# A change to a kernel

A Trainium2 kernel in Tile for eight cores. Each change is traced through the code before it is run; then its result is given, and at the end why.

## The inputs

From the reference program:

~~~python
D_MODEL = 2048
BATCH = 1
SEQ = 256
DEPTH = 2
CHUNK = 64
RET_HEADS = 8
RET_HEAD_DIM = D_MODEL // 16
RET_WIDTH = RET_HEADS * RET_HEAD_DIM
LRU_WIDTH = D_MODEL // 2
LRU_GROUPS = 16
LRU_GROUP_DIM = LRU_WIDTH // LRU_GROUPS
CONV_W = 4
LRU_C = 8.0
MIX_WIDTH = RET_WIDTH + LRU_WIDTH
IN_WIDTH = 4 * RET_WIDTH + 2 * LRU_WIDTH
D_FF = ((8 * D_MODEL // 3 + 255) // 256) * 256
ROPE_BASE = 10000.0
EPS = 1e-6
kernel_name = "hybrid_retention_rglru_swiglu"
_drawn_inputs = setup_float32
def setup_float32(seed: int = 0) -> dict:
    key = jax.random.key(0)
    ks = jax.random.split(key, 20)
    f32 = jnp.float32
    def nrm(k, shape, scale):
        return jax.random.normal(k, shape, f32) * scale
    def gain(k, shape):
        return 1.0 + 0.02 * jax.random.normal(k, shape, f32)
    u = jax.random.uniform(ks[13], (DEPTH, LRU_WIDTH), f32, 0.9, 0.999)
    a0 = u ** (1.0 / LRU_C)
    lam = jnp.log(a0) - jnp.log1p(-a0)
    return {
        "x": nrm(ks[0], (BATCH, SEQ, D_MODEL), 1.0),
        "norm1_g": gain(ks[1], (DEPTH, D_MODEL)),
        "w_in": nrm(ks[2], (DEPTH, D_MODEL, IN_WIDTH), D_MODEL ** -0.5),
        "ret_gn_g": gain(ks[3], (DEPTH, RET_WIDTH)),
        "lru_conv_w": nrm(ks[4], (DEPTH, CONV_W, LRU_WIDTH), CONV_W ** -0.5),
        "lru_conv_b": nrm(ks[5], (DEPTH, LRU_WIDTH), 0.01),
        "lru_wa": nrm(ks[6], (DEPTH, LRU_GROUPS, LRU_GROUP_DIM, LRU_GROUP_DIM), LRU_GROUP_DIM ** -0.5),
        "lru_ba": nrm(ks[7], (DEPTH, LRU_WIDTH), 0.01),
        "lru_wx": nrm(ks[8], (DEPTH, LRU_GROUPS, LRU_GROUP_DIM, LRU_GROUP_DIM), LRU_GROUP_DIM ** -0.5),
        "lru_bx": nrm(ks[9], (DEPTH, LRU_WIDTH), 0.01),
        "lru_lambda": lam,
        "lru_norm_g": gain(ks[10], (DEPTH, LRU_WIDTH)),
        "w_out": nrm(ks[11], (DEPTH, MIX_WIDTH, D_MODEL), MIX_WIDTH ** -0.5),
        "norm2_g": gain(ks[12], (DEPTH, D_MODEL)),
        "ffn_w_gate": nrm(ks[14], (DEPTH, D_MODEL, D_FF), D_MODEL ** -0.5),
        "ffn_w_up": nrm(ks[15], (DEPTH, D_MODEL, D_FF), D_MODEL ** -0.5),
        "ffn_w_down": nrm(ks[16], (DEPTH, D_FF, D_MODEL), D_FF ** -0.5),
        "final_g": gain(ks[17], (D_MODEL,)),
    }
def setup_float32(seed=0):
    import zlib
    import numpy as np
    out = dict(_drawn_inputs(seed))
    spreads = {}
    factors = {'ret_gn_g': 5.821,
     'lru_ba': 21.531,
     'lru_bx': 8.0,
     'lru_norm_g': 3.199,
     'norm2_g': 3.268,
     'final_g': 7.986}
    for name, (base, spread) in spreads.items():
        noise = np.random.default_rng([zlib.crc32(name.encode()), seed]).standard_normal(out[name].shape)
        drawn = base * np.exp(spread * noise) if base else spread * noise
        out[name] = __import__('jax').numpy.asarray(drawn.astype(out[name].dtype))
    for name, factor in factors.items():
        out[name] = (out[name] * factor).astype(out[name].dtype)
    return out
def setup_inputs():
    return {k: jnp.asarray(v).astype(jnp.bfloat16) for k, v in setup_float32(0).items()}
~~~

## The kernel

This version passes the check below. Lines that stand in the diff are not repeated here, as marked.

~~~python
import numpy as np
import concourse.bass as bass
from concourse import mybir
BF = mybir.dt.bfloat16
F32 = mybir.dt.float32
ALU = mybir.AluOpType
ACTF = mybir.ActivationFunctionType
EIGHT = ("core_a", "core_b", "hbm")
EPS = 1e-6
T, TH, D, NS = 256, 128, 2048, 16
FF = 704
def input_shard_spec():
    last2 = (None, EIGHT)
    return {
        "w_out": (None, None, EIGHT),
        "ffn_w_gate": (None, None, EIGHT),
        "ffn_w_up": (None, None, EIGHT),
        "ffn_w_down": (None, EIGHT, None),
        "ret_gn_g": last2,
        "lru_conv_w": (None, None, EIGHT),
        "lru_conv_b": last2,
        "lru_wa": (None, EIGHT, None, None),
        "lru_ba": last2,
        "lru_wx": (None, EIGHT, None, None),
        "lru_bx": last2,
        "lru_lambda": last2,
        "lru_norm_g": last2,
        "norm2_g": last2,
        "final_g": (EIGHT,),
    }
def _tables():
    dk = 128
    inv = 1.0 / (10000.0 ** (np.arange(0, dk, 2, dtype=np.float64) / dk))
    ang = np.arange(T, dtype=np.float64)[None, :] * inv[:, None]
    cos = np.concatenate([np.cos(ang), np.cos(ang)], 0)
    sin = np.concatenate([np.sin(ang), -np.sin(ang)], 0)
    rot = np.stack([cos, sin], 1).astype(np.float32)
    dec = np.zeros((8, 128, 2, 128), np.float64)
    c = np.arange(128)[:, None]
    a = np.arange(128)[None, :]
    for h in range(8):
        lg = np.log1p(-np.exp2(-5.0 - h))
        same = (c // 64) == (a // 64)
        dec[h, :, 0] = np.where(same, np.exp(lg * np.abs(a - c)), np.where(c < a, np.exp(lg * (a - c)), 0.0))
# ... lines 45 to 50 stand in the diff
    rot_np, dec_np, eye_np = _tables()
    rot_d = nc.inline_tensor(rot_np, name="rot_tab")
    dec_d = nc.inline_tensor(dec_np, name="dec_tab")
    eye_d = nc.inline_tensor(eye_np, name="eye_tab")
    x = ins["x"]
    out = outs[0]
    AX = mybir.AxisListType
    def bc(ap, n):
        return ap.unsqueeze(1).to_broadcast([ap.shape[0], n, ap.shape[1]])
    def bcl(ap, n):
        return ap.unsqueeze(2).to_broadcast([ap.shape[0], ap.shape[1], n])
    with (
        tc.sbuf_pool(name="const", bufs=1) as cp,
        tc.sbuf_pool(name="wts", bufs=1) as wp,
        tc.sbuf_pool(name="xch", bufs=1) as xp,
        tc.sbuf_pool(name="work", bufs=1) as sp,
        tc.psum_pool(name="ps", bufs=8) as pp,
    ):
        def psum(shape, dt=F32):
            t = pp.tile([128, 512], F32, name="ps")
            n = int(np.prod(shape[1:]))
            ap = t[:]
            if dt != F32:
                ap = ap.bitcast(dt)
            ap = ap[: shape[0], :n]
            if len(shape) == 3:
                ap = ap.rearrange("p (a b) -> p a b", a=shape[1])
            return ap
        def work(shape, dt, name, bufs=None):
            return sp.tile(shape, dt, name=name, **({"bufs": bufs} if bufs else {}))
        xbuf = [xp.tile([128, 8, 258], BF, name=f"xbuf{h}") for h in range(2)]
        mbuf = [xp.tile([128, 8, 258], BF, name=f"mbuf{h}") for h in range(2)]
        pbuf = [xp.tile([128, 8, TH], BF, name=f"pbuf{h}") for h in range(2)]
        dbuf = [xp.tile([128, 8, 256], BF, name=f"dbuf{h}") for h in range(2)]
        fbuf = [xp.tile([128, 8, 258], BF, name=f"fbuf{h}") for h in range(2)]
        psend = [xp.tile([128, 8, TH], BF, name=f"psend{h}") for h in range(2)]
        dsend = [xp.tile([128, 8, 256], BF, name=f"dsend{h}") for h in range(2)]
        def xT(h, s):
            return xbuf[h][:, s // 2, (s % 2) * TH : (s % 2 + 1) * TH]
        SYNC = mybir.DependencyInfo(mybir.DependencyClass.Sync, mybir.DependencyReason.DATA)
        stream = []
        DEPTH = 4
        def load(out_ap, in_ap):
            i = SP.dma_start(out=out_ap, in_=in_ap)
            if len(stream) >= DEPTH:
                tc.add_manual_dep(i.ins, stream[-DEPTH].name, SYNC, reason="pace")
            stream.append(i.ins)
        xv = x[0].rearrange("(h p) d -> p h d", p=128)
        xt = [fbuf[h][:].rearrange("p r f -> p (r f)")[:, 0:D] for h in range(2)]
        junk = [dbuf[h][:].rearrange("p r f -> p (r f)") for h in range(2)]
        for q in range(2):
            load(xt[0][:, q * 1024 : (q + 1) * 1024], xv[:, 0, q * 1024 : (q + 1) * 1024])
        eye = cp.tile([128, 128], F32, name="eye")
        A.dma_start(out=eye[:], in_=eye_d[:, :])
        pid = SP.partition_id()
        pidg = G.partition_id()
        pidv = V.partition_id()
        pida = A.partition_id()
        wcol = [SP.snap((pid >> 2).with_bounds(min_val=0, max_val=1) * 3072 + j * 1024 + ((pid + j) & 3) * 256) for j in range(3)]
        pslot = [V.snap(((pidv + j) & 3) * 2) for j in range(3)]
# ... lines 111 to 154 stand in the diff
        nrow = 0
        def prow(nm, n, ap):
            nonlocal nrow
            G.dma_start(out=prm[nrow : nrow + n], in_=ap)
            rows[nm] = nrow
            nrow += n
        prow("g1", 16, ins["norm1_g"][0].rearrange("(s p) -> s p", p=128))
        prow("cw", 8, ins["lru_conv_w"].rearrange("l j p -> (l j) p"))
        prow("cb", 2, ins["lru_conv_b"][:, :])
        prow("lam", 2, ins["lru_lambda"][:, :])
        prow("ba", 2, ins["lru_ba"][:, :])
        prow("bx", 2, ins["lru_bx"][:, :])
        prow("ng", 2, ins["lru_norm_g"][:, :])
        prow("gn", 2, ins["ret_gn_g"][:, :])
        prow("n2", 4, ins["norm2_g"].rearrange("l (c p) -> (l c) p", c=2))
        prow("n1", 2, ins["norm1_g"][1, bass.ds(pidg * 256, 256)].rearrange("(c p) -> c p", c=2))
        wax = cp.tile([128, 2, 2, 128], BF, name="wax")
        V.memset(wax[:], 0.0)
        for j, nm in enumerate(("lru_wa", "lru_wx")):
            for g in range(2):
                G.dma_start(
                    out=wax[g * 64 : (g + 1) * 64, :, j, g * 64 : (g + 1) * 64],
                    in_=ins[nm][:, g].rearrange("l i j -> i l j"),
                )
        rot = cp.tile([128, 2, T], F32, name="rot")
        G.dma_start(out=rot[:], in_=rot_d[:, :, :])
        dec = cp.tile([128, 2, 128], F32, name="dec")
        G.dma_start(out=dec[:], in_=dec_d[bass.ds(pidg * 128, 128)])
        xo = cp.tile([128, 2, 256], BF, name="xo")
# ... lines 184 to 194 stand in the diff
        V.memset(ones[:], 1.0)
        onec = cp.tile([128, 1], BF, name="onec")
        V.memset(onec[:], 1.0)
        for h in range(2):
            G.memset(psend[h][:], 0.0)
        pcol = cp.tile([128, NR], F32, name="pcol")
        pt_ = psum([128, NR], BF)
        PE.transpose(pt_, prm[0:NR], eyeb[0:NR, 0:NR])
        V.tensor_copy(pcol[:], pt_)
        def col(nm, i=0, n=1):
            r = rows[nm] + i
            return pcol[:, r : r + n]
        lf = cp.tile([128, 2], F32, name="lf")
        l1 = cp.tile([128, 2], F32, name="l1")
        ca = cp.tile([128, 2], F32, name="ca")
        cpos = cp.tile([128, 2], F32, name="cpos")
        c2a = cp.tile([128, 2], F32, name="c2a")
        A.activation(lf[:], col("lam", 0, 2), ACTF.Abs)
        A.activation(l1[:], lf[:], ACTF.Exp, scale=-1.0)
        A.activation(lf[:], l1[:], ACTF.Ln, bias=1.0)
        V.tensor_scalar(l1[:], col("lam", 0, 2), -1.0, 0.0, ALU.mult, ALU.max)
        V.tensor_tensor(l1[:], l1[:], lf[:], ALU.add)
        V.tensor_scalar(ca[:], l1[:], -4.0, None, ALU.mult)
        V.tensor_scalar(cpos[:], l1[:], 4.0, None, ALU.mult)
        V.tensor_scalar(c2a[:], l1[:], -8.0, None, ALU.mult)
        hb_ = cp.tile([128, 4], F32, name="hb_")
        V.tensor_scalar(hb_[:], col("ba", 0, 4), 0.5, None, ALU.mult)
        hgn = cp.tile([128, 2], F32, name="hgn")
        V.tensor_scalar(hgn[:], col("gn", 0, 2), 0.5, None, ALU.mult)
        hng = cp.tile([128, 2], F32, name="hng")
        V.tensor_scalar(hng[:], col("ng", 0, 2), 0.25, None, ALU.mult)
        cwd = cp.tile([128, 2, 4, 128], BF, name="cwd")
        for l in range(2):
            for j in range(4):
# ... lines 229 to 242 stand in the diff
            p = psum([128, 128])
# ... lines 244 to 267 stand in the diff
                p = psum([128, 4, 128], BF)
                for i in range(4):
                    s = q * 4 + i
                    PE.transpose(p[:, i], xt[h][:, s * 128 : (s + 1) * 128], eyeb[:])
                o = xbuf[h][:, q * 2 : q * 2 + 2, 0:256].rearrange("p r (c t) -> p r c t", c=2)
                V.tensor_tensor(
                    o, p.rearrange("p (r c) t -> p r c t", c=2),
                    col("g1", q * 4, 4).rearrange("p (r c) -> p r c", c=2).unsqueeze(3).to_broadcast([128, 2, 2, TH]),
                    ALU.mult,
                )
            r = work([128, TH], F32, "rst", bufs=4)
            row_bcast(r[:], rc[:])
            rst[h] = r
        xres = [xo[:, h] for h in range(2)]
        nsem = 28
        shared = [t[:] for t in (*xbuf, *mbuf, *pbuf, *dbuf, *fbuf)]
        with tc.collective(replica_groups=[list(range(8))], shared_outs=shared, sems=nsem) as cc:
            sem_it = iter(cc.sems)
            def send(dst, src):
                sem = next(sem_it)
                inc = cc.remote_dma_broadcast_einops(dst, src, remote_sem=sem, repeat="R p f -> S p R f")
                cc.wait_inc(sem, inc, acquire=[dst])
            def send_a2a(dst, src):
                sem = next(sem_it)
                inc = cc.remote_dma_broadcast_einops(dst, src, remote_sem=sem, rearrange="R P S F -> S P R F")
                cc.wait_inc(sem, inc, acquire=[dst])
            xin = [work([128, 3 + T], BF, f"xin{l}") for l in range(2)]
            for l in range(2):
                G.memset(xin[l][:, 0:3], 0.0)
# ... lines 297 to 521 stand in the diff
                ov = out[0, h * TH : (h + 1) * TH].rearrange("p (r f) -> p r f", r=8)
                SP.dma_start(out=ov[:, 0:4], in_=ot[:, 0:4])
# ... lines 524 to 548 stand in the diff
~~~

## The check

Each version is built for the chip and then run in the instruction-level simulator with its race detector on. The run must end, and the outputs must be finite and agree with the reference within bounds. A version can fail by a data race, a semaphore race, a deadlock, NaN or inf, wrong values, a read of memory that it has not written, or a refusal by the build. The simulator fills memory that was never written with NaN and refuses most reads of bytes that still belong to an earlier tile. Tile gives a tile its slot at its first write; tiles of one tag take their slots in the order in which the code first writes them, while other ready work may be reordered; a deadlock over slots is found when the kernel is built.

## Change 1, to the kernel above

~~~diff
--- before.py
+++ after.py
@@ -45,6 +45,49 @@
         dec[h, :, 1] = np.exp(lg * (a + 128 - c))
     dec *= dk ** -0.5
     return rot, dec.astype(np.float32).reshape(1024, 2, 128), np.eye(128, dtype=np.float32)
+class Order:
+    def __init__(self, warm):
+        self.now = 0.0
+        self.at = {}
+        self.chains = []
+        self.warm = warm
+    def fire(self, ev, dt=0.0):
+        self.at[ev] = self.now + dt
+    def spawn(self, gen, dt=0.0):
+        self.chains.append([self.now + dt, gen])
+    def _wake(self, c):
+        return self.at.get(c[0], 1e9) if isinstance(c[0], str) else c[0]
+    def due(self):
+        while True:
+            ready = [c for c in self.chains if self._wake(c) <= self.now]
+            if not ready:
+                return
+            c = min(ready, key=self._wake)
+            try:
+                y = next(c[1])
+                c[0] = y if isinstance(y, str) else max(self._wake(c), self.now) + y
+            except StopIteration:
+                self.chains.remove(c)
+    def until(self, ev):
+        self.due()
+        while self.at.get(ev, 1e9) > self.now:
+            t = min([self.at.get(ev, 1e9)] + [self._wake(c) for c in self.chains])
+            assert t < 1e8, ev
+            self.idle(t)
+            self.due()
+    def idle(self, t):
+        while t - self.now > 1.5:
+            self.warm()
+            self.now += 1.0
+        self.now = t
+    def run(self, gen):
+        for dt in gen:
+            self.now += dt
+            self.due()
+    def drain(self):
+        while self.chains:
+            self.idle(max(self.now, min(self._wake(c) for c in self.chains)))
+            self.due()
 def kernel(tc, ins, outs):
     nc = tc.nc
     V, A, G, PE, SP = nc.vector, nc.scalar, nc.gpsimd, nc.tensor, nc.sync
@@ -111,44 +154,38 @@
         rsl = {}
         for nm, e, p in (("v", V, pidv), ("g", G, pidg), ("a", A, pida)):
             rsl[nm] = [e.snap(((p >> 1) + (4 - j)) & 3) for j in range(3)]
+        win = [wp.tile([128, NS, 256], BF, name=f"win{j}") for j in range(3)]
+        wout = wp.tile([128, NS, 256], BF, name="wout")
+        ta = wp.tile([128, NS, 768], BF, name="wgu_a")
+        tu = wp.tile([128, NS, 256], BF, name="wgu_u")
+        tg = wp.tile([128, NS, 384], BF, name="wgu_g")
+        FOFF = [0, 128, 320, 448, 576, 256]
+        wdn = [wp.tile([128 if k < 5 else 64, D], BF, name=f"wdn{k}") for k in range(6)]
+        S4 = [slice(s0, s0 + 4) for s0 in range(0, 16, 4)]
         def load_win(l, j):
             W = ins["w_in"][l].rearrange("(s p) c -> p s c", p=128)
-            t = wp.tile([128, NS, 256], BF, name=f"win{j}")
-            for s0 in range(0, 16, 4):
-                load(t[:, s0 : s0 + 4], W[:, s0 : s0 + 4, bass.ds(wcol[j], 256)])
-            return t
+            for sl in S4:
+                load(win[j][:, sl], W[:, sl, bass.ds(wcol[j], 256)])
         def load_wout(l):
-            t = wp.tile([128, NS, 256], BF, name="wout")
             W = ins["w_out"][l].rearrange("(s p) c -> p s c", p=128)
-            for s0 in range(0, 16, 4):
-                load(t[:, s0 : s0 + 4], W[:, s0 : s0 + 4])
-            return t
-        def load_gu(l):
-            ta = wp.tile([128, NS, 768], BF, name="wgu_a")
-            tu = wp.tile([128, NS, 256], BF, name="wgu_u")
-            tg = wp.tile([128, NS, 384], BF, name="wgu_g")
+            for sl in S4:
+                load(wout[:, sl], W[:, sl])
+        def load_gu(l, part):
             Wg = ins["ffn_w_gate"][l].rearrange("(s p) c -> p s c", p=128)
             Wu = ins["ffn_w_up"][l].rearrange("(s p) c -> p s c", p=128)
-            for s0 in range(0, 16, 4):
-                sl = slice(s0, s0 + 4)
-                load(ta[:, sl, 0:320], Wg[:, sl, 0:320])
-                load(tu[:, sl], Wu[:, sl, 0:256])
-            for s0 in range(0, 16, 4):
-                sl = slice(s0, s0 + 4)
-                load(tg[:, sl], Wg[:, sl, 320:704])
-                load(ta[:, sl, 320:768], Wu[:, sl, 256:704])
-            return ta, tu, tg
-        FOFF = [0, 128, 320, 448, 576, 256]
+            for sl in S4:
+                if part == 0:
+                    load(ta[:, sl, 0:320], Wg[:, sl, 0:320])
+                    load(tu[:, sl], Wu[:, sl, 0:256])
+                else:
+                    load(tg[:, sl], Wg[:, sl, 320:704])
+                    load(ta[:, sl, 320:768], Wu[:, sl, 256:704])
         def load_dn(l):
             W = ins["ffn_w_down"][l]
-            res = []
-            for k in range(6):
-                n = 128 if k < 5 else 64
-                t = wp.tile([n, D], BF, name=f"wdn{k}")
-                for q in range(2):
-                    load(t[:, q * 1024 : (q + 1) * 1024], W[FOFF[k] : FOFF[k] + n, q * 1024 : (q + 1) * 1024])
-                res.append(t)
-            return res
+            for q in range(2):
+                for k in range(6):
+                    n = 128 if k < 5 else 64
+                    load(wdn[k][:, q * 1024 : (q + 1) * 1024], W[FOFF[k] : FOFF[k] + n, q * 1024 : (q + 1) * 1024])
         NR = 42
         prm = cp.tile([NR, 128], BF, name="prm")
         rows = {}
@@ -184,11 +221,15 @@
         G.dma_start(out=xo[:], in_=xv[:, :, bass.ds(pidg * 256, 256)])
         fg = cp.tile([128, 256], BF, name="fg")
         G.dma_start(out=fg[:], in_=ins["final_g"][:].partition_broadcast(128))
-        win = [None, None]
-        win[0] = [load_win(0, 0)]
+        load_win(0, 0)
         for q in range(2):
             load(xt[1][:, q * 1024 : (q + 1) * 1024], xv[:, 1, q * 1024 : (q + 1) * 1024])
-        win[0] += [load_win(0, j) for j in (1, 2)]
+        load_win(0, 1)
+        load_win(0, 2)
+        load_wout(0)
+        load_gu(0, 0)
+        load_gu(0, 1)
+        load_dn(0)
         eyeb = cp.tile([128, 128], BF, name="eyeb")
         V.tensor_copy(eyeb[:], eye[:])
         ones = cp.tile([128, 128], F32, name="ones")
@@ -229,14 +270,7 @@
                 G.tensor_scalar(cwd[:, l, j], eye[:], col("cw", l * 4 + j), None, ALU.mult)
         I32 = mybir.dt.int32
         def rsqrt_col(dst, src):
-            xh = work([128, 1], F32, "nr_x", bufs=2)
-            y = work([128, 1], F32, "nr_y", bufs=2)
-            t = work([128, 1], F32, "nr_t", bufs=2)
-            V.tensor_scalar(y[:].bitcast(I32), src.bitcast(I32), -0.5, float(0x5F3759DF), ALU.mult, ALU.add)
-            V.tensor_scalar(xh[:], src, -0.5, None, ALU.mult)
-            for i in range(3):
-                V.tensor_scalar(t[:], y[:], y[:], xh[:], ALU.mult, ALU.mult)
-                V.scalar_tensor_tensor(dst if i == 2 else y[:], t[:], 1.5, y[:], ALU.add, ALU.mult)
+            G.tensor_scalar(dst, src, EPS, -0.5, ALU.add, ALU.pow)
         def row_bcast(dst, c):
             dg = work([128, 128], F32, "dg", bufs=2)
             V.tensor_scalar(dg[:], eye[:], c, None, ALU.mult)
@@ -244,24 +278,29 @@
             PE.matmul(p, ones[:], dg[:], start=True, stop=True)
             A.copy(dst, p)
         rst = [None, None]
-        def rstd_of(buf, n, row=True):
+        def rstd_chain(buf, h, ev):
             ss = work([128, 1], F32, "ss", bufs=2)
             rc = work([128, 1], F32, "rc", bufs=4)
             V.tensor_reduce(ss[:], buf[:, :, 256:258], AX.XY, ALU.add)
-            V.tensor_scalar(ss[:], ss[:], 1.0 / n, EPS, ALU.mult, ALU.add)
+            yield 0.3
             rsqrt_col(rc[:], ss[:])
-            if not row:
-                return rc
+            yield 0.7
+            dg = work([128, 128], F32, "dg", bufs=2)
+            V.tensor_scalar(dg[:], eye[:], rc[:], None, ALU.mult)
+            yield 0.35
+            p = psum([128, 128])
+            PE.matmul(p, ones[:], dg[:], start=True, stop=True)
+            yield 0.4
             r = work([128, TH], F32, "rst", bufs=4)
-            row_bcast(r[:], rc[:])
-            return r
+            A.copy(r[:], p)
+            rst[h] = r
+            sch.fire(ev, 0.3)
         def hilo(dst, src):
             V.tensor_copy(dst[:, 0:1], src)
             V.tensor_tensor(dst[:, 1:2], src, dst[:, 0:1], ALU.subtract)
         def load_x0(h):
             ss = work([128, 1], F32, "ss", bufs=2)
-            A.activation(junk[h], xt[h], ACTF.Square, accum_out=ss[:])
-            V.tensor_scalar(ss[:], ss[:], 1.0 / D, EPS, ALU.mult, ALU.add)
+            A.activation(junk[h], xt[h], ACTF.Square, scale=D**-0.5, accum_out=ss[:])
             rc = work([128, 1], F32, "rc", bufs=4)
             rsqrt_col(rc[:], ss[:])
             for q in range(4):
@@ -297,225 +336,324 @@
             kT = [None, None]
             vS = [None, None]
             hst = [None, None]
+            MM = 0.068
+            wtile = pp.tile([128, 512], F32, name="ps")
+            def warm():
+                for _ in range(8):
+                    PE.matmul(wtile[:, 0:128], eyeb[:], eyeb[:], start=True, stop=True)
+            sch = Order(warm)
             def stage_in(l, h):
                 if l > 0:
-                    rst[h] = rstd_of(xbuf[h], D)
-                rb = rst[h][:]
+                    sch.spawn(rstd_chain(xbuf[h], h, f"r{l}{h}"))
+                else:
+                    sch.fire(f"r{l}{h}")
                 for j in range(3):
                     p = psum([128, 2, TH])
                     for e in range(2):
                         for s in range(NS):
                             PE.matmul(
-                                p[:, e], win[l][j][:, s, e * 128 : (e + 1) * 128], xT(h, s), start=s == 0, stop=s == NS - 1
+                                p[:, e], win[j][:, s, e * 128 : (e + 1) * 128], xT(h, s), start=s == 0, stop=s == NS - 1
                             )
-                    V.tensor_tensor(psend[h][:, bass.ds(pslot[j], 2)], p, bc(rb, 2), ALU.mult)
-                send_a2a(pbuf[h][:], psend[h][:])
-            def stage_mix(l, h):
-                rv_, rg_, ra_ = rsl["v"], rsl["g"], rsl["a"]
-                pb = pbuf[h]
-                def slot(r, half, j):
-                    return pb[:, bass.ds(r[j] + half * 4, 1)].squeeze(1)
-                pay = work([128, 258], BF, "mpay", bufs=2)
+                            if s % 4 == 3:
+                                yield 4 * MM
+                    sch.spawn(in_evac(l, h, j, p), 0.25)
+            def in_evac(l, h, j, p):
+                yield f"r{l}{h}"
+                V.tensor_tensor(psend[h][:, bass.ds(pslot[j], 2)], p, bc(rst[h][:], 2), ALU.mult)
+                yield 0.45
+                if j == 2:
+                    send_a2a(pbuf[h][:], psend[h][:])
+                    sch.fire(f"p{l}{h}", 1.9)
+                    pay = work([128, 258], BF, "mpay", bufs=2)
+                    sh = {}
+                    sch.spawn(lru_chain(l, h, pay, sh))
+                    sch.spawn(ret_chain(l, h, pay, sh))
+            rv_, rg_, ra_ = rsl["v"], rsl["g"], rsl["a"]
+            def slot(h, r, half, j):
+                return pbuf[h][:, bass.ds(r[j] + half * 4, 1)].squeeze(1)
+            def mix_done(l, h, pay, sh):
+                sh["n"] = sh.get("n", 0) + 1
+                if sh["n"] == 2:
+                    send(mbuf[h][:], pay[:])
+                    sch.fire(f"m{l}{h}", 2.1)
+            def lru_chain(l, h, pay, sh):
+                yield f"p{l}{h}"
                 o0 = h * TH
-                V.tensor_copy(xin[l][:, 3 + o0 : 3 + o0 + TH], slot(rv_, 1, 1))
+                V.tensor_copy(xin[l][:, 3 + o0 : 3 + o0 + TH], slot(h, rv_, 1, 1))
+                ys = work([128, TH], F32, "ys", bufs=2)
+                G.tensor_copy(ys[:], slot(h, rg_, 1, 2))
+                yield 0.25
                 pc = psum([128, TH])
                 for j in range(4):
                     PE.matmul(pc, cwd[:, l, j], xin[l][:, o0 + j : o0 + j + TH], start=j == 0, stop=j == 3)
+                yield 0.45
                 xcb = work([128, TH], BF, "xcb", bufs=2)
                 A.activation(xcb[:], pc, ACTF.Identity, bias=col("cb", l))
+                yield 0.4
                 pg = psum([128, 2, TH])
                 for j in range(2):
                     PE.matmul(pg[:, j], wax[:, l, j], xcb[:], start=True, stop=True)
+                u = work([128, TH], F32, "u", bufs=2)
+                A.activation(u[:], ys[:], ACTF.Square)
+                yield 0.35
                 th = work([128, 2, TH], F32, "th", bufs=2)
                 A.activation(th[:, 0], pg[:, 0], ACTF.Tanh, bias=hb_[:, l : l + 1], scale=0.5)
+                A.activation(th[:, 1], pg[:, 1], ACTF.Tanh, bias=hb_[:, 2 + l : 3 + l], scale=0.5)
+                G.tensor_scalar(u[:], u[:], 0.044715, 1.0, ALU.mult, ALU.add)
+                G.tensor_tensor(u[:], u[:], ys[:], ALU.mult)
+                yield 0.45
                 av = work([128, TH], F32, "av")
-                a2 = work([128, TH], F32, "a2")
+                z = work([128, TH], F32, "a2")
                 tl = work([128, TH], F32, "tl")
-                A.activation(a2[:], th[:, 0], ACTF.Exp, bias=c2a[:, l : l + 1], scale=c2a[:, l : l + 1])
+                A.activation(z[:], th[:, 0], ACTF.Exp, bias=c2a[:, l : l + 1], scale=c2a[:, l : l + 1])
                 A.activation(tl[:], th[:, 0], ACTF.Tanh, bias=cpos[:, l : l + 1], scale=cpos[:, l : l + 1])
                 A.activation(av[:], th[:, 0], ACTF.Exp, bias=ca[:, l : l + 1], scale=ca[:, l : l + 1])
-                A.activation(th[:, 1], pg[:, 1], ACTF.Tanh, bias=hb_[:, 2 + l : 3 + l], scale=0.5)
-                qk = work([128, 2, TH], BF, "qk", bufs=3)
-                for i, (E, r) in enumerate(((V, rv_), (G, rg_))):
-                    ra = work([128, TH], F32, f"ra{i}")
-                    rb_ = work([128, TH], F32, f"rb{i}")
-                    qs = slot(r, 0, i)
-                    E.tensor_tensor(ra[:], qs, rot[:, 0, o0 : o0 + TH], ALU.mult)
-                    E.tensor_tensor(rb_[0:64], qs[64:128], rot[64:128, 1, o0 : o0 + TH], ALU.mult)
-                    E.tensor_tensor(rb_[64:128], qs[0:64], rot[0:64, 1, o0 : o0 + TH], ALU.mult)
-                    E.tensor_tensor(qk[:, i], ra[:], rb_[:], ALU.add)
-                kT[h] = qk
-                z = a2
-                V.scalar_tensor_tensor(z[:], a2[:], 1.0, tl[:], ALU.add, ALU.mult)
+                A.activation(u[:], u[:], ACTF.Tanh, scale=0.7978845608028654)
                 gx = work([128, TH], F32, "gx")
                 G.tensor_scalar(gx[:], th[:, 1], 1.0, None, ALU.add)
                 G.tensor_tensor(gx[:], gx[:], xcb[:], ALU.mult)
+                yield 1.0
+                V.scalar_tensor_tensor(z[:], z[:], 1.0, tl[:], ALU.add, ALU.mult)
+                yield 0.33
                 G.tensor_tensor(gx[:], gx[:], z[:], ALU.mult)
+                G.tensor_scalar(u[:], u[:], 1.0, None, ALU.add)
+                G.tensor_tensor(u[:], u[:], ys[:], ALU.mult)
                 y_ = work([128, TH], F32, "sq_y")
                 t_ = work([128, TH], F32, "sq_t")
                 V.tensor_scalar(y_[:].bitcast(I32), z[:].bitcast(I32), -0.5, float(0x5F3759DF), ALU.mult, ALU.add)
+                yield 0.3
                 for _ in range(2):
                     V.tensor_tensor(t_[:], y_[:], y_[:], ALU.mult)
+                    yield 0.33
                     V.scalar_tensor_tensor(t_[:], t_[:], -0.5, z[:], ALU.mult, ALU.mult)
+                    yield 0.33
                     V.scalar_tensor_tensor(y_[:], t_[:], 1.5, y_[:], ALU.add, ALU.mult)
+                    yield 0.33
                 V.tensor_tensor(gx[:], gx[:], y_[:], ALU.mult)
+                yield 0.33
                 hs = work([128, TH], F32, "hs", bufs=2)
                 init = 0.0 if h == 0 else hst[0][:, TH - 1 : TH]
                 V.tensor_tensor_scan(hs[:], av[:], gx[:], init, ALU.mult, ALU.add)
                 hst[h] = hs
-                ys = work([128, TH], F32, "ys")
-                G.tensor_copy(ys[:], slot(rg_, 1, 2))
-                u = work([128, TH], F32, "u", bufs=2)
-                A.activation(u[:], ys[:], ACTF.Square)
-                G.tensor_scalar(u[:], u[:], 0.044715, 1.0, ALU.mult, ALU.add)
-                G.tensor_tensor(u[:], u[:], ys[:], ALU.mult)
-                A.activation(u[:], u[:], ACTF.Tanh, scale=0.7978845608028654)
-                G.tensor_scalar(u[:], u[:], 1.0, None, ALU.add)
-                G.tensor_tensor(u[:], u[:], ys[:], ALU.mult)
+                yield 0.45
                 yy = work([128, TH], F32, "yy")
                 V.tensor_tensor(yy[:], u[:], hs[:], ALU.mult)
+                yield 0.33
                 sq = work([128, TH], BF, "sqm")
-                A.activation(sq[:], yy[:], ACTF.Square, scale=0.25)
+                A.activation(sq[:], yy[:], ACTF.Square, scale=0.25 / 32.0)
                 V.tensor_scalar(pay[:, TH : 2 * TH], yy[:], hng[:, l : l + 1], None, ALU.mult)
+                yield 0.45
                 pq = psum([128, 1])
                 PE.matmul(pq, sq[:], onec[:], start=True, stop=True)
+                yield 0.25
                 hilo(pay[:, 256:258], pq)
+                yield 0.4
+                mix_done(l, h, pay, sh)
+            def ret_chain(l, h, pay, sh):
+                yield f"p{l}{h}"
+                o0 = h * TH
+                qk = work([128, 2, TH], BF, "qk", bufs=3)
+                tmp = []
+                for i, (E, r) in enumerate(((V, rv_), (G, rg_))):
+                    ra = work([128, TH], F32, f"ra{i}")
+                    rb_ = work([128, TH], F32, f"rb{i}")
+                    qs = slot(h, r, 0, i)
+                    E.tensor_tensor(ra[:], qs, rot[:, 0, o0 : o0 + TH], ALU.mult)
+                    E.tensor_tensor(rb_[0:64], qs[64:128], rot[64:128, 1, o0 : o0 + TH], ALU.mult)
+                    E.tensor_tensor(rb_[64:128], qs[0:64], rot[0:64, 1, o0 : o0 + TH], ALU.mult)
+                    tmp.append((E, ra, rb_))
+                vf = work([128, TH], BF, "vf")
+                A.copy(vf[:], slot(h, ra_, 0, 2))
+                gf = work([128, TH], F32, "gf")
+                A.copy(gf[:], slot(h, ra_, 1, 0))
+                yield 0.35
                 pv = psum([128, 128], BF)
-                vf = work([128, TH], BF, "vf")
-                A.copy(vf[:], slot(ra_, 0, 2))
                 PE.transpose(pv, vf[:], eyeb[:])
+                tg = work([128, TH], F32, "tg", bufs=2)
+                A.activation(tg[:], gf[:], ACTF.Tanh, scale=0.5)
+                yield 0.4
                 v = work([128, 128], BF, "v", bufs=3)
                 A.copy(v[:], pv)
                 vS[h] = v
-                gf = work([128, TH], F32, "gf")
-                G.tensor_copy(gf[:], slot(rg_, 1, 0))
-                tg = work([128, TH], F32, "tg")
-                A.activation(tg[:], gf[:], ACTF.Tanh, scale=0.5)
-                G.tensor_scalar(tg[:], tg[:], 1.0, None, ALU.add)
-                G.tensor_tensor(tg[:], tg[:], gf[:], ALU.mult)
+                for i, (E, ra, rb_) in enumerate(tmp):
+                    E.tensor_tensor(qk[:, i], ra[:], rb_[:], ALU.add)
+                kT[h] = qk
+                yield 1.2
                 nk = h + 1
                 psc = psum([128, nk, TH])
                 PE.matmul(psc[:, 0], qk[:, 1], qk[:, 0], start=True, stop=True)
                 if h == 1:
                     PE.matmul(psc[:, 1], kT[0][:, 1], qk[:, 0], start=True, stop=True)
+                G.tensor_scalar(tg[:], tg[:], 1.0, None, ALU.add)
+                G.tensor_tensor(tg[:], tg[:], gf[:], ALU.mult)
+                yield 0.3
                 sc = work([128, 2, TH], BF, "sc")
                 V.tensor_tensor(sc[:, 0:nk], psc, dec[:, 0:nk], ALU.mult)
+                yield 0.5
                 po = psum([128, 128])
                 PE.matmul(po, sc[:, 0], v[:], start=True, stop=h == 0)
                 if h == 1:
                     PE.matmul(po, sc[:, 1], vS[0][:], start=False, stop=True)
+                yield 0.3
                 bs = work([128, 6], F32, "bs")
                 mv = work([128, 2], F32, "mv")
                 V.bn_stats(bs[:], po)
+                yield 0.33
                 V.bn_aggr(mv[:], bs[:])
+                yield 0.3
                 rv = work([128, 1], F32, "rv", bufs=2)
-                V.tensor_scalar(mv[:, 1:2], mv[:, 1:2], EPS, None, ALU.add)
                 rsqrt_col(rv[:], mv[:, 1:2])
+                yield 0.7
                 on = work([128, 128], BF, "on")
                 V.tensor_scalar(on[:], po, mv[:, 0:1], rv[:], ALU.subtract, ALU.mult)
+                yield 0.5
                 pt = psum([128, 128], BF)
                 PE.transpose(pt, on[:], eyeb[:])
+                yield 0.3
                 V.scalar_tensor_tensor(pay[:, 0:TH], pt, hgn[:, l : l + 1], tg[:], ALU.mult, ALU.mult)
-                send(mbuf[h][:], pay[:])
-            def x_send(h, xn, gcols):
+                yield 0.4
+                mix_done(l, h, pay, sh)
+            def x_chain(h, xn, gcols, ev):
                 pay = work([128, 258], BF, "xpay", bufs=2)
                 ss = work([128, 1], F32, "xss", bufs=2)
                 jk = work([128, 256], F32, "xjk")
-                A.activation(jk[:], xn[:], ACTF.Square, accum_out=ss[:])
-                hilo(pay[:, 256:258], ss[:])
+                ps_ = []
                 for c in range(2):
                     p = psum([128, 128])
                     PE.transpose(p, xn[:, c * 128 : (c + 1) * 128], eye[:])
-                    g = gcols[:, c : c + 1]
-                    if c == 0:
-                        A.activation(pay[:, 0:128], p, ACTF.Copy, scale=g)
-                    else:
-                        V.tensor_scalar(pay[:, 128:256], p, g, None, ALU.mult)
+                    ps_.append(p)
+                A.activation(jk[:], xn[:], ACTF.Square, scale=D**-0.5, accum_out=ss[:])
+                yield 0.5
+                V.tensor_scalar(pay[:, 0:128], ps_[0], gcols[:, 0:1], None, ALU.mult)
+                A.activation(pay[:, 128:256], ps_[1], ACTF.Copy, scale=gcols[:, 1:2])
+                hilo(pay[:, 256:258], ss[:])
+                yield 0.6
                 send(xbuf[h][:], pay[:])
-            def stage_wo(l, h, wo):
+                sch.fire(ev, 2.1)
+            def stage_wo(l, h):
+                sch.spawn(wo_col(l, h))
                 p = psum([128, 2, 256])
                 for part in (1, 0):
                     for rr in range(8):
                         PE.matmul(
-                            p[:, part], mbuf[h][:, rr, part * TH : (part + 1) * TH], wo[:, part * 8 + rr],
+                            p[:, part], mbuf[h][:, rr, part * TH : (part + 1) * TH], wout[:, part * 8 + rr],
                             start=rr == 0, stop=rr == 7,
                         )
-                rc = rstd_of(mbuf[h], 1024, row=False)
+                        yield 2 * MM
+                sch.spawn(wo_evac(l, h, p), 0.25)
+            rcol = [None, None]
+            def wo_col(l, h):
+                ss = work([128, 1], F32, "ss", bufs=2)
+                V.tensor_reduce(ss[:], mbuf[h][:, :, 256:258], AX.XY, ALU.add)
+                yield 0.3
+                rc = work([128, 1], F32, "rc", bufs=4)
+                rsqrt_col(rc[:], ss[:])
+                rcol[h] = rc
+            def wo_evac(l, h, p):
                 t = work([128, 256], F32, "wot")
-                V.scalar_tensor_tensor(t[:], p[:, 1], rc[:], xres[h], ALU.mult, ALU.add)
+                V.scalar_tensor_tensor(t[:], p[:, 1], rcol[h][:], xres[h], ALU.mult, ALU.add)
+                yield 0.45
                 xn = work([128, 256], F32, f"xres{h}", bufs=2)
                 V.tensor_tensor(xn[:], p[:, 0], t[:], ALU.add)
                 xres[h] = xn[:]
-                x_send(h, xn, col("n2", l * 2, 2))
+                yield 0.45
+                yield from x_chain(h, xn, col("n2", l * 2, 2), f"y{l}{h}")
             hh = [[None] * 3, [None] * 3]
-            def stage_gu(l, h, wgu, gi):
-                ta, tu, tg = wgu
+            def stage_gu(l, h, gi):
                 if gi == 0:
-                    rst[h] = rstd_of(xbuf[h], D)
-                rb = rst[h][:]
+                    sch.spawn(rstd_chain(xbuf[h], h, f"s{l}{h}"))
                 nt = 2 if gi < 2 else 1
                 p = psum([128, 4, TH])
-                def mm(i, wt, c):
+                p2 = psum([128, TH]) if gi == 1 else None
+                def mm(o, wt, c):
                     for s in range(NS):
-                        PE.matmul(p[:, i], wt[:, s, c : c + 128], xT(h, s), start=s == 0, stop=s == NS - 1)
+                        PE.matmul(o, wt[:, s, c : c + 128], xT(h, s), start=s == 0, stop=s == NS - 1)
+                        if s % 4 == 3:
+                            yield 4 * MM
                 for t in range(nt):
                     if gi == 0:
-                        mm(t, ta, t * 128)
-                        mm(nt + t, tu, t * 128)
+                        yield from mm(p[:, t], ta, t * 128)
+                        yield from mm(p[:, nt + t], tu, t * 128)
                     else:
-                        mm(t, tg, ((gi - 1) * 2 + t) * 128)
-                        mm(nt + t, ta, 384 + ((gi - 1) * 2 + t) * 128)
-                if gi == 2:
-                    mm(2, ta, 256)
-                gs = work([128, 2, TH], BF, "gs", bufs=2)
-                th = work([128, 2, TH], BF, "gth", bufs=2)
-                us = work([128, 2, TH], BF, "us", bufs=2)
+                        yield from mm(p[:, t], tg, ((gi - 1) * 2 + t) * 128)
+                        yield from mm(p[:, nt + t], ta, 384 + ((gi - 1) * 2 + t) * 128)
                 hv = work([128, 2, TH], BF, f"hh{gi}", bufs=2)
                 hh[h][gi] = hv
-                V.tensor_tensor(gs[:, 0:nt], p[:, 0:nt], bc(rb, nt), ALU.mult)
-                V.tensor_tensor(us[:, 0:nt], p[:, nt : 2 * nt], bc(rb, nt), ALU.mult)
-                if gi == 2:
-                    V.tensor_tensor(gs[0:64, 1], p[0:64, 2], rb[0:64], ALU.mult)
-                    V.tensor_tensor(us[0:64, 1], p[64:128, 2], rb[64:128], ALU.mult)
-                def glu(ap):
-                    A.activation(th[ap], gs[ap], ACTF.Tanh, scale=0.5)
-                    V.scalar_tensor_tensor(gs[ap], th[ap], 1.0, gs[ap], ALU.add, ALU.mult)
-                    V.tensor_tensor(hv[ap], gs[ap], us[ap], ALU.mult)
-                if gi < 2:
-                    glu((slice(0, 128), slice(0, 2)))
-                else:
-                    glu((slice(0, 128), 0))
-                    glu((slice(0, 64), 1))
-            def stage_dn(l, h, wdn):
-                hs = [hh[h][0][:, 0], hh[h][0][:, 1], hh[h][1][:, 0], hh[h][1][:, 1], hh[h][2][:, 0], hh[h][2][0:64, 1]]
+                full = slice(0, 128)
+                sch.spawn(glu(l, h, gi, p[:, 0:nt], p[:, nt : 2 * nt], hv, (full, slice(0, nt)), None), 0.25)
+                if gi == 1:
+                    yield from mm(p2, ta, 256)
+                    hq = work([64, TH], BF, "hhq", bufs=2)
+                    hh[h].append(hq) if len(hh[h]) < 4 else hh[h].__setitem__(3, hq)
+                    sch.spawn(glu(l, h, 3, p2[0:64], p2[64:128], hq, slice(0, 64), 64), 0.25)
+            def glu(l, h, gi, pg, pu, hv, ap, n):
+                yield f"s{l}{h}"
+                rb = rst[h][:]
+                sh = [128, 2, TH] if n is None else [64, TH]
+                sfx = "" if n is None else "q"
+                gs = work(sh, BF, "gs" + sfx, bufs=2)
+                th = work(sh, BF, "gth" + sfx, bufs=2)
+                us = work(sh, BF, "us" + sfx, bufs=2)
+                nt = pg.shape[1]
+                V.tensor_tensor(gs[ap], pg, bc(rb, nt) if n is None else rb[0:64], ALU.mult)
+                yield 0.45
+                A.activation(th[ap], gs[ap], ACTF.Tanh, scale=0.5)
+                V.tensor_tensor(us[ap], pu, bc(rb, nt) if n is None else rb[64:128], ALU.mult)
+                yield 0.5
+                V.scalar_tensor_tensor(gs[ap], th[ap], 1.0, gs[ap], ALU.add, ALU.mult)
+                yield 0.4
+                V.tensor_tensor(hv[ap], gs[ap], us[ap], ALU.mult)
+                sch.fire(f"h{l}{h}{gi}", 0.4)
+            def stage_dn(l, h):
+                hs = [hh[h][0][:, 0], hh[h][0][:, 1], hh[h][1][:, 0], hh[h][1][:, 1], hh[h][2][:, 0], hh[h][3][:]]
                 for n in range(4):
                     p = psum([128, 512])
-                    for k in range(6):
-                        PE.matmul(p, hs[k], wdn[k][:, n * 512 : (n + 1) * 512], start=k == 0, stop=k == 5)
-                    o = dsend[h][:, 2 * n : 2 * n + 2].rearrange("p r f -> p (r f)")
-                    A.activation(o[:, 0:256], p[:, 0:256], ACTF.Copy, scale=0.5)
-                    V.tensor_scalar(o[:, 256:512], p[:, 256:512], 0.5, None, ALU.mult)
-                send_a2a(dbuf[h][:], dsend[h][:])
-            def stage_sum(l, h):
+                    for i, k in enumerate((0, 1, 2, 3, 5, 4)):
+                        PE.matmul(p, hs[k], wdn[k][:, n * 512 : (n + 1) * 512], start=i == 0, stop=i == 5)
+                        yield 4 * MM
+                    sch.spawn(dn_evac(l, h, n, p), 0.25)
+            def dn_evac(l, h, n, p):
+                o = dsend[h][:, 2 * n : 2 * n + 2].rearrange("p r f -> p (r f)")
+                A.activation(o[:, 0:256], p[:, 0:256], ACTF.Copy, scale=0.5)
+                V.tensor_scalar(o[:, 256:512], p[:, 256:512], 0.5, None, ALU.mult)
+                yield 0.5
+                if n == 3:
+                    send_a2a(dbuf[h][:], dsend[h][:])
+                    sch.fire(f"d{l}{h}", 2.6)
+                    sch.spawn(sum_chain(l, h))
+            def sum_chain(l, h):
+                yield f"d{l}{h}"
                 p = psum([128, 256])
                 for rr in range(8):
                     PE.matmul(p, eyeb[:], dbuf[h][:, rr], start=rr == 0, stop=rr == 7)
+                sch.now += 8 * 2 * MM
+                yield 1.3
                 if l == 0:
                     xn = work([128, 256], F32, f"xres{h}", bufs=2)
                     V.tensor_tensor(xn[:], p, xres[h], ALU.add)
                     xres[h] = xn[:]
-                    x_send(h, xn, col("n1", 0, 2))
+                    yield 0.5
+                    yield from x_chain(h, xn, col("n1", 0, 2), f"x{l + 1}{h}")
                     return
                 xn = work([128, 256], F32, "xfin", bufs=2)
                 V.tensor_tensor(xn[:], p, xres[h], ALU.add)
+                yield 0.5
                 pay = work([128, 258], BF, "fpay", bufs=2)
                 jk = work([128, 256], F32, "xjk")
                 fss = work([128, 1], F32, "xss", bufs=2)
-                A.activation(jk[:], xn[:], ACTF.Square, accum_out=fss[:])
+                A.activation(jk[:], xn[:], ACTF.Square, scale=D**-0.5, accum_out=fss[:])
                 V.tensor_tensor(pay[:, 0:256], xn[:], fg[:], ALU.mult)
+                yield 0.45
                 hilo(pay[:, 256:258], fss[:])
+                yield 0.4
                 send(fbuf[h][:], pay[:])
-                fs = rstd_of(fbuf[h], D, row=False)
+                yield 2.1
+                ss = work([128, 1], F32, "ss", bufs=2)
+                fs = work([128, 1], F32, "rc", bufs=4)
+                V.tensor_reduce(ss[:], fbuf[h][:, :, 256:258], AX.XY, ALU.add)
+                yield 0.3
+                rsqrt_col(fs[:], ss[:])
+                yield 0.7
                 ot = work([128, 8, 256], BF, "ot")
                 V.tensor_scalar(ot[:, 0:4], fbuf[h][:, 0:4, 0:256], fs[:], None, ALU.mult)
                 A.activation(ot[:, 4:8], fbuf[h][:, 4:8, 0:256], ACTF.Copy, scale=fs[:])
@@ -524,25 +662,36 @@
                 A.dma_start(out=ov[:, 4:8], in_=ot[:, 4:8])
             load_x0(0)
             load_x0(1)
-            for l in range(2):
-                wo = load_wout(l)
-                wgu = load_gu(l)
-                wdn = load_dn(l)
-                stage_in(l, 0)
-                stage_mix(l, 0)
-                stage_in(l, 1)
-                if l == 0:
-                    win[1] = [load_win(1, j) for j in range(3)]
-                stage_wo(l, 0, wo)
-                stage_mix(l, 1)
-                stage_gu(l, 0, wgu, 0)
-                stage_wo(l, 1, wo)
-                stage_gu(l, 0, wgu, 1)
-                stage_gu(l, 0, wgu, 2)
-                stage_dn(l, 0, wdn)
-                stage_gu(l, 1, wgu, 0)
-                stage_sum(l, 0)
-                stage_gu(l, 1, wgu, 1)
-                stage_gu(l, 1, wgu, 2)
-                stage_dn(l, 1, wdn)
-                stage_sum(l, 1)
+            plan = [
+                ("in", 0, 0), ("in", 0, 1), ("wo", 0, 0), ("gu", 0, 0, 0), ("wo", 0, 1), ("gu", 0, 0, 1), ("gu", 0, 0, 2),
+                ("dn", 0, 0), ("gu", 0, 1, 0), ("gu", 0, 1, 2), ("in", 1, 0), ("gu", 0, 1, 1), ("dn", 0, 1), ("wo", 1, 0),
+                ("gu", 1, 0, 0), ("in", 1, 1), ("gu", 1, 0, 1), ("gu", 1, 0, 2), ("dn", 1, 0), ("wo", 1, 1),
+                ("gu", 1, 1, 0), ("gu", 1, 1, 1), ("gu", 1, 1, 2), ("dn", 1, 1),
+            ]
+            fn = {"in": stage_in, "wo": stage_wo, "gu": stage_gu, "dn": stage_dn}
+            sch.fire("x00")
+            sch.fire("x01", 6.0)
+            with tc.manual_schedule(engines={mybir.EngineType.PE}):
+                done = set()
+                for st in plan:
+                    nm, l, h = st[:3]
+                    for ev in {"in": ["x"], "wo": ["m"], "gu": ["y"], "dn": ["h"]}[nm]:
+                        if ev == "h":
+                            for gi in (0, 1, 2, 3):
+                                sch.until(f"h{l}{h}{gi}")
+                        else:
+                            sch.until(f"{ev}{l}{h}")
+                    sch.run(fn[nm](*st[1:]))
+                    if l == 0:
+                        done.add(st)
+                        if st == ("in", 0, 1):
+                            for j in range(3):
+                                load_win(1, j)
+                        if st == ("wo", 0, 1):
+                            load_wout(1)
+                        if st == ("gu", 0, 1, 1):
+                            load_gu(1, 0)
+                            load_gu(1, 1)
+                        if st == ("dn", 0, 1):
+                            load_dn(1)
+                sch.drain()
~~~

### Trace

1. The diff, hunk by hunk.
- `Order`: a trace-time scheduler of generators; `idle` calls `warm()`.
- Weight tiles `win`, `wout`, `ta`, `tu`, `tg`, `wdn` are allocated once and reloaded in place.
- All layer-0 weight loads are issued at the start on SP.
- `rsqrt_col` becomes one GpSimd `tensor_scalar` with `ALU.add, ALU.pow`.
- `rstd_chain` replaces `rstd_of`; the 1/n moves into the `Square` scale.
- `wtile` takes tag `ps` (8 banks); `warm` writes it. The stages become generators.
- `plan` runs under `tc.manual_schedule(engines={PE})`, with layer-1 reloads in between.

2. Scales. `Square` with `scale=D**-0.5` gives x²/2048, and `0.25/32` gives (0.25y)²/1024. `rsqrt_col` adds `EPS`, which also covers the removed add on `mv[:, 1:2]`. The arithmetic agrees with the old lines.

3. `G.tensor_scalar(dst, src, EPS, -0.5, ALU.add, ALU.pow)`. All sources (`ss`, `mv`) and destinations are fp32 SBUF, so GpSimd touches no PSUM. On whether GpSimd accepts `pow`, the Trainium skill does not say. This is the first new instruction traced, in `load_x0(0)`, and stays open as a possible refusal.

4. Events at trace time. `until` asserts `t < 1e8`. Each awaited event has a producer:
- `x00` and `x01` are fired directly; `x1h` comes from `sum_chain(0,h)`.
- `m` comes from `mix_done`, `y` from `wo_evac`.
- `h{l}{h}3` comes from the `gi == 1` glu; `("gu",0,1,1)` precedes `("dn",0,1)`.
Does `wo_evac` find `rcol[h]` unset? `wo_col` finishes about 0.44 after spawn; `wo_evac` is spawned after 16 × 0.136 = 2.2. It is set by then.

5. Semaphores. Per (l,h): a2a on `pbuf`, send on `mbuf`, send on `xbuf`, a2a on `dbuf`, then `xbuf` or `fbuf`. That is 5 × 4 = 20 of `nsem = 28`, each used once.

6. Reloads. `load_win(1,j)` is traced after `("in",0,1)`, `load_wout(1)` after `("wo",0,1)`, `load_gu(1,·)` after `("gu",0,1,1)`, `load_dn(1)` after `("dn",0,1)`. Each is the last layer-0 reader. Each first layer-1 reader comes later in `plan`. The local `tg` in `ret_chain` shadows only there.

7. `wtile`. Its first write is the first `warm`. `("in",0,0)` ends at 24 × 0.272/… : 8 yields per j, 3 j, 0.272 each = 6.53, past `x01` at 6.0. `("in",0,1)` ends at 13.06. `until("m00")` idles; `warm` fires only for gaps above 1.5, as after a send (2.1). Later warms keep it live, so 7 banks remain for the rest. It is never read, and only PE writes it.

8. PSUM slots, `gu` group 0. Under a fixed PE order, a new tile's first write needs a release that does not depend on a later PE instruction. In `stage_gu(gi=0)`, `p` is held until `glu`, which needs `rst`. The `rst` matmul is traced inside the writes of `p`. It needs a second bank while `p` is open. Live then: `wtile`, `p`, and a few chain tiles of the other half (`po`, `pt`, `pc`, `pg`); well under 8. In `stage_in(l=1)` the `rst` matmul falls at the end of j=0. No cycle over banks shows in these places.

9. Interleaved accumulation. A chain's matmul with `start=True` lands between the matmuls of an open group. The Trainium skill, PSUM — Partial Sum Buffer, states that `first_mm` clears bits only in the output's own bank. Each `psum()` is a full `[128, 512]` tile, so another tile's start leaves the group alone. Within `p`, group e=0 ends before e=1 starts.

10. Tags with one slot across the two halves. Do chains of h=0 and h=1 overlap? For layer 0: `p00` fires near 6.53 + 0.25 + 0.45 + 1.9 ≈ 9.2–9.4. `lru_chain` yields sum to about 7.3, ending near 17. `p01` fires near 13.06 + 0.7 + 1.9 = 15.7. `lru(0,1)` first writes `av`, `a2`, `tl`, `gx` 1.9 later, near 17.6, after `lru(0,0)` has traced its scan and its last `gx` read. `ret(0,1)` writes `vf`, `gf`, `ra`, `rb` at 15.7; `ret(0,0)` read `gf` last about 2 after its start. All earlier readers are traced first.

11. Tag clash: `th`, `tg`, `u`, `ys` have `bufs=2`; work tag `tg` differs from `wgu_g`. `xjk` has one writer per tile and no reader. `ss` (bufs 2) is released by `rsqrt_col` 0.3 later.

12. `qk` and `v`, `bufs=3`, with the new order. First writes: (0,0), (0,1), (1,0), (1,1). `ret(0,1)` reads `kT[0]` early, long before `("in",1,0)` replaces it. `ret(1,1)` reads `kT[0]` of layer 1. `hst[0]` with `hs` bufs 2 follows the same pattern. The names point to the right layer.

13. `hh` tags, `bufs=2`. Order for `hh0`: (0,0), (0,1), (1,0), (1,1). (1,0) is first written after `("gu",1,0,0)`, when `dn(0,0)` and `dn(0,1)` are both traced. `hhq` is [64,128]; `wdn[5]` has 64 partitions and `FOFF[5] = 256`, matching `ta[:, :, 256:384]`: gate columns 256–319, up columns 256–319. `pu = p2[64:128]` pairs with `rb[64:128]`; one input is PSUM.

14. `rst[h]` in `glu(0,1,1)`. `("in",1,0)` precedes it but sets `rst[0]` only; `rst[1]` still holds `s01`. Slots, bufs 4: x0(0), x0(1), s00, s01, r10, s10, r11, s11. r10 needs x0(0) free, yes. r11 is spawned while s10 is live and s01 is finished. Four suffice.

15. Shared buffers. Can a fast core overwrite `xbuf[0]` while a slow core still reads it? The `x10` send follows the `dbuf[0]` a2a, which needs every core's `dsend[0]`, which depends on its `gu(0,0,·)` matmuls and its `rstd_chain` read. The `y` send follows `mbuf`, which depends on every core's `in` matmuls. `dbuf[1]` and `fbuf[1]` serve as `junk` and `xt`, used in `load_x0` before any send. The data chain orders them.

16. `x_chain` and `dn_evac` read PSUM from two engines. `ps_[0]` and `ps_[1]` are separate banks. `dn_evac` reads one tile from ACT and DVE; Tile serialises same-bank pairs within a tensor.

17. Queues. SP: reloads wait on PE readers traced before them; the output DMA comes last. GpSimd now carries `rsqrt_col` on the critical path, a matter of time only. How `manual_schedule` treats instructions outside the block, and the pacing edge `add_manual_dep` across it, is not in the printed lines. SBUF growth is small (`hhq`, `gsq`, second `ys`, `tg`).

18. Weighing. No printed line gives a certain fault. The possible ones, by order met: refusal of `pow` on GpSimd; a slot deadlock under the fixed PE order, which steps 8 and 10 did not produce. The riskiest new access is the in-place reload of `ta`/`tg`, closed by `if st == ("gu", 0, 1, 1)` following the last layer-0 reader. The forecast is a pass, with real risk of a build refusal or deadlock.

Verdict before the run: it passes the check (chance of passing: 52 in 100).

### Result

The version was refused by the build.

~~~text
AssertionError: tensor_scalar on nc.gpsimd: op0=add and op1=pow must each be one of bypass, add, subtract, mult, max, min, is_equal, is_gt, is_ge, is_le, is_lt, the Pool engine's TENSOR_SCALAR op set (neuron-cc: NCC_IXCG966 "Instruction engine check failed (Pool)"; a bit-vector op pair is a Vector-engine-only form there, NCC_IBIR766). not_equal and the bit-vector ops run on nc.vector.tensor_scalar; divide, pow, mod and abs_max on neither engine's tensor_scalar
~~~

## Trying a fix

The build rejects `tensor_scalar` on `nc.gpsimd` with op0=add and op1=pow. The only printed line with that pair is the new body of `rsqrt_col`, `G.tensor_scalar(dst, src, EPS, -0.5, ALU.add, ALU.pow)`, first traced by `load_x0(0)`; step 3 left this refusal open. The message bars `pow` from both engines' `tensor_scalar`, so changing `G` to `V` cures nothing. A repair needs (src + `EPS`)^-0.5 from allowed operations. With the callers left as they are, `EPS` must be added inside, because the change removed it from every caller. Mending the helper serves all five call sites: `load_x0`, `rstd_chain`, `ret_chain`, `wo_col` and `sum_chain`. The old Newton steps on `V` supply the root in forms that the first kernel already passed with.

~~~diff
--- before.py
+++ after.py
@@ -271,5 +271,13 @@
         I32 = mybir.dt.int32
         def rsqrt_col(dst, src):
-            G.tensor_scalar(dst, src, EPS, -0.5, ALU.add, ALU.pow)
+            xh = work([128, 1], F32, "nr_x", bufs=2)
+            y = work([128, 1], F32, "nr_y", bufs=2)
+            t = work([128, 1], F32, "nr_t", bufs=2)
+            V.tensor_scalar(y[:], src, EPS, None, ALU.add)
+            V.tensor_scalar(xh[:], y[:], -0.5, None, ALU.mult)
+            V.tensor_scalar(y[:].bitcast(I32), y[:].bitcast(I32), -0.5, float(0x5F3759DF), ALU.mult, ALU.add)
+            for i in range(3):
+                V.tensor_scalar(t[:], y[:], y[:], xh[:], ALU.mult, ALU.mult)
+                V.scalar_tensor_tensor(dst if i == 2 else y[:], t[:], 1.5, y[:], ALU.add, ALU.mult)
         def row_bcast(dst, c):
             dg = work([128, 128], F32, "dg", bufs=2)
~~~

Every operation is an add or a multiply on `V`, and three Newton steps give the accuracy of the first kernel. `xh` reads `y` before the seed overwrites it. No `yield` splits the helper, so its three small tags, two slots each, cannot be held across chains. The refusal came early in the build, so a slot deadlock or a fault in the `manual_schedule` block may still be hidden. That is the main risk; a pass is somewhat likelier. Chance of passing: 66 in 100.

The patched version passed the check.

The run confirms that the refusal is gone and that no other fault stopped the check; the patched version was not run on a chip. The patch cures the fault. It gives up one part of the change: the root goes back from one GpSimd instruction to nine on VectorE at each call. The new scales, the single `EPS` in the helper and `plan` stay. No other printed line uses `pow`.

## Why change 1 failed

The deciding rule is that the instruction, the engine and the operation are checked together: an operation that exists in `ALU` is not thereby legal in every instruction form. The rule comes from the build's own message. Before the change these lines were protected because `rsqrt_col` built the root from a bit-trick seed and three Newton steps, using multiplies and adds only.

On a chip. The build refuses this version, so no program exists and nothing reaches a chip.

The trace in hindsight. Step 3 reached the line and wrote that it "stays open as a possible refusal". It settled operand memory and dtype, and left the op itself unresolved. Step 18 then said "No printed line gives a certain fault" and forecast a pass. The printed code pointed the other way: every printed `tensor_scalar` of the passing kernel uses only `mult`, `add`, `max` or `subtract`, and reciprocal square roots were spelled out as Newton steps, a form that `lru_chain` still keeps. An unproven op met in `load_x0(0)`, before the new plan is traced, should have ranked above a pass.

Step 3 also calls it "the first new instruction traced"; the rescaled `Square` in `load_x0` comes just before it. Step 10 gives the `lru_chain` yields as about 7.3; they sum to 7.72. Its conclusion stands, because the scan, the last read of `av` and `gx`, comes 5.84 into the chain, before the second half first writes them near 17.6. The slot deadlock named in step 18 did not occur in the patched version, which leaves `plan` and its yields unchanged.

To carry over. When a change replaces a Newton sequence with a single ALU op, check that op against the op set of that instruction on that engine: `pow` is refused in `tensor_scalar` on GpSimd and VectorE, so moving the line between them does not help. An op that no passing line uses is not thereby illegal, but it stays an open risk of refusal that scheduling checks, even if they all close, do not lower.
